# A change to a kernel

A Trainium2 kernel in Tile. Each change is traced through the code before it is run; then its result is given, and at the end why.

## The inputs

From the reference program:

~~~python
D_MODEL = 1024
BATCH = 1
SEQ = 512
DEPTH = 1
CHUNK = 64
D_MIX = D_MODEL
D_A = D_MIX // 2
D_B = D_MIX - D_A
H_A = 8
DH_A = D_A // H_A
H_B = 8
DH_B = D_B // H_B
SGU_BLOCK = 128
Q_BLOCK = 128
D_FF = 2816
N_SUB = 3
OFF_Z_A = 0
OFF_Q = 2 * D_A
OFF_K = OFF_Q + D_B
OFF_V = OFF_K + D_B
OFF_F = OFF_V + D_B
N_IN = OFF_F + H_B
EPS = 1e-6
NEG_INF = -1e30
kernel_name = 'hybrid_sgu_fox_macaron_block'
_first_inputs = setup_inputs
_narrow_inputs = setup_inputs
_drawn_inputs = setup_inputs
def setup_inputs(seed: int = 0) -> dict:
    key = jax.random.key(seed)
    ks = jax.random.split(key, 20)
    f32 = jnp.float32
    n = lambda k, shape, s: jax.random.normal(k, shape, f32) * s
    return {
        'x': n(ks[0], (BATCH, SEQ, D_MODEL), 1.0),
        'c': n(ks[1], (BATCH, D_MODEL), 1.0),
        'w_ada': n(ks[2], (DEPTH, D_MODEL, N_SUB * 3 * D_MODEL), 0.1 * D_MODEL ** -0.5),
        'b_ada': n(ks[3], (DEPTH, N_SUB * 3 * D_MODEL), 0.01),
        'norm_pre_g': 1.0 + n(ks[4], (DEPTH, N_SUB, D_MODEL), 0.02),
        'norm_post_g': 1.0 + n(ks[5], (DEPTH, N_SUB, D_MODEL), 0.02),
        'ffn_w_gate': n(ks[6], (DEPTH, 2, D_MODEL, D_FF), D_MODEL ** -0.5),
        'ffn_w_up': n(ks[7], (DEPTH, 2, D_MODEL, D_FF), D_MODEL ** -0.5),
        'ffn_w_down': n(ks[8], (DEPTH, 2, D_FF, D_MODEL), D_FF ** -0.5),
        'w_in': n(ks[9], (DEPTH, D_MODEL, N_IN), D_MODEL ** -0.5),
        'sgu_ln_g': 1.0 + n(ks[10], (DEPTH, D_A), 0.02),
        'sgu_ln_b': n(ks[11], (DEPTH, D_A), 0.02),
        'sgu_w': n(ks[12], (DEPTH, H_A, SGU_BLOCK, SGU_BLOCK), SGU_BLOCK ** -0.5),
        'sgu_b': 1.0 + n(ks[13], (DEPTH, H_A, SGU_BLOCK), 0.02),
        'fox_b_f': 2.0 + n(ks[14], (DEPTH, H_B), 0.5),
        'gnorm_a_g': 1.0 + n(ks[15], (DEPTH, D_A), 0.02),
        'gnorm_b_g': 1.0 + n(ks[16], (DEPTH, D_B), 0.02),
        'w_out': n(ks[17], (DEPTH, D_MIX, D_MODEL), D_MIX ** -0.5),
    }
def setup_inputs(seed=0):
    import zlib
    import numpy as np
    out = dict(_first_inputs(seed))
    spreads = {}
    factors = {'norm_post_g': 2.973,
     'sgu_ln_g': 8.0,
     'sgu_ln_b': 8.0,
     'sgu_b': 7.465,
     'gnorm_a_g': 5.815,
     'gnorm_b_g': 5.674}
    for name, (base, spread) in spreads.items():
        noise = np.random.default_rng([zlib.crc32(name.encode()), seed]).standard_normal(out[name].shape)
        drawn = base * np.exp(spread * noise) if base else spread * noise
        out[name] = __import__('jax').numpy.asarray(drawn.astype(out[name].dtype))
    for name, factor in factors.items():
        out[name] = (out[name] * factor).astype(out[name].dtype)
    return out
def setup_inputs(seed=0):
    out = dict(_narrow_inputs(seed))
    wider = {'sgu_ln_g': 6.95, 'sgu_ln_b': 6.8, 'sgu_b': 6.5, 'gnorm_a_g': 4.9, 'gnorm_b_g': 4.91}
    for name, times in wider.items():
        mean = out[name].mean()
        out[name] = (mean + times * (out[name] - mean)).astype(out[name].dtype)
    return out
def setup_inputs(seed=0):
    import zlib
    import numpy as np
    out = dict(_drawn_inputs(seed))
    spreads = {}
    factors = {}
    for name, (base, spread) in spreads.items():
        noise = np.random.default_rng([zlib.crc32(name.encode()), seed]).standard_normal(out[name].shape)
        drawn = base * np.exp(spread * noise) if base else spread * noise
        out[name] = __import__('jax').numpy.asarray(drawn.astype(out[name].dtype))
    for name, factor in factors.items():
        out[name] = (out[name] * factor).astype(out[name].dtype)
    return out
~~~

## The kernel

This version passes the check below. Parts that the changes do not touch are left out, as marked.

~~~python
from contextlib import ExitStack
import numpy as np
import concourse.bass as bass
import concourse.tile as tile
from concourse import mybir
from concourse._compat import with_exitstack
F32 = mybir.dt.float32
F32R = mybir.dt.float32r
BF16 = mybir.dt.bfloat16
I32 = mybir.dt.int32
AF = mybir.ActivationFunctionType
ALU = mybir.AluOpType
AX = mybir.AxisListType
P = 128
D = 1024
KT = D // P
T = 512
TT = T // P
HT = T // 2
FF = 2816
NF = FF // P
GROUPS = (range(0, 7), range(7, 14), range(14, 22))
NH = 8
DH = 64
NVF = NH * (DH + 1)
EPS = 1e-6
AHEAD = 2
LAG = 1
MM = 1 / 2400
FILL = (1.45, 1.0)
NDVE = 4
FIRST_K = {
# ... lines 33 to 41 left out
WSLOT = 1040
GSLOT = 1024
HALVES = (slice(0, HT), slice(HT, T))
ALL = slice(0, T)
C_GPRE, C_GPOST, C_BADA, C_C, C_GA, C_GB, C_BS = 0, 24, 48, 120, 128, 132, 136
NCOL = 144
@with_exitstack
def kernel_body(ctx: ExitStack, tc: tile.TileContext, a: dict, out: bass.AP):
    nc = tc.nc
    PSUM = bass.MemoryType.PSUM
    cst = ctx.enter_context(tc.tile_pool(name="cst", bufs=1))
    xp = ctx.enter_context(tc.tile_pool(name="xp", bufs=4))
    hp_ = ctx.enter_context(tc.tile_pool(name="hp", bufs=8))
    yp_ = ctx.enter_context(tc.tile_pool(name="yp", bufs=4))
    wp = ctx.enter_context(tc.tile_pool(name="wp", bufs=8))
    rp = ctx.enter_context(tc.tile_pool(name="rp", bufs=2))
    t2p = ctx.enter_context(tc.tile_pool(name="t2p", bufs=4))
    c1p = ctx.enter_context(tc.tile_pool(name="c1p", bufs=1))
    smp = ctx.enter_context(tc.tile_pool(name="smp", bufs=2))
    ps_mm = ctx.enter_context(tc.tile_pool(name="ps_mm", bufs=6, space=PSUM))
    ps_ax = ctx.enter_context(tc.tile_pool(name="ps_ax", bufs=2, space=PSUM))
    def xtile(shape, dt, name):
        return xp.tile(shape, dt, tag="x", name=name)
    def htile(shape, dt, name):
        return hp_.tile(shape, dt, tag="h", name=name)
    def ytl(shape, dt, name):
        return yp_.tile(shape, dt, tag="y", name=name)
    def wtile(shape, dt, name):
        return wp.tile(shape, dt, tag="w", name=name)
    def t2(name, dt=F32):
        return t2p.tile([P, T], dt, tag="t2", name=name)
    def c1(name, dt=F32):
        return c1p.tile([P, HT], dt, tag="c1", name=name, bufs=5)
    def psmm(name):
        return ps_mm.tile([P, T], F32, tag="mm", name=name)
    def psax(name):
        return ps_ax.tile([P, T], F32, tag="ax", name=name)
    cols = cst.tile([P, NCOL], F32, name="cols")
    nc.sync.dma_start(cols, a["cols"])
    k128 = cst.tile([P, 3 * P], F32, name="k128")
    nc.sync.dma_start(k128, a["k128"])
    ident, fold, ones_d = (k128[:, i * P : (i + 1) * P] for i in range(3))
    eps_col = cst.tile([P, 1], F32, name="eps_col")
    nc.vector.memset(eps_col, EPS)
    x = []
    for k in range(KT):
        xk = cst.tile([P, T], F32, name=f"x{k}", tag=f"x{k}")
        nc.sync.dma_start(xk, a["xT"][:, k, :])
        x.append(xk)
    one_col = cst.tile([P, 1], F32, name="one_col")
    nc.vector.memset(one_col, 1.0)
    side = []
    def beside(gen):
        th = [gen, 0.0]
        side.append(th)
        return th
    def tick(us):
        for th in list(side):
            th[1] += us
            while th[1] > 0:
                step = next(th[0], None)
                if step is None:
                    side.remove(th)
                    break
                th[1] -= step
    def finish_side(th):
        for _ in th[0]:
            pass
        if th in side:
            side.remove(th)
    loads = []
    def expect(src, width):
        loads.append((src, width))
    arrived = []
    def load_next():
        if loads:
            src, width = loads.pop(0)
            raw = rp.tile([P, 2 * WSLOT], F32, tag="raw", name="raw")
            nc.sync.dma_start(raw[:, :width], src)
            arrived.append(raw)
    class Pair:
        def __init__(self, n):
            self.n, self.raw, self.u, self.done = n, arrived.pop(0), [None, None], 0
        def hi(self, j, alloc=None):
            w = [P, 2, WSLOT] if alloc is None else [P, 2, D]
            self.u[j] = (alloc or wtile)(w, F32R, "wu")
            nc.scalar.copy(self.u[j][:, 0, : self.n], self.raw[:, j * self.n : (j + 1) * self.n])
        def lo(self, j, eng=None):
            u, n = self.u[j], self.n
            (eng or nc.vector).tensor_sub(u[:, 1, :n], self.raw[:, j * n : (j + 1) * n], u[:, 0, :n].bitcast(F32))
            self.done += 1
            if self.done == 2:
                load_next()
    def pair(n, eng=None, alloc=None):
        p = Pair(n)
        for j in range(2):
            p.hi(j, alloc)
            p.lo(j, eng)
        return p.u
    def mm3(ps, lh, ll, rh, rl, start, stop):
        nc.tensor.matmul(ps, lhsT=lh, rhs=rh, start=start, stop=False)
        nc.tensor.matmul(ps, lhsT=lh, rhs=rl, start=False, stop=False)
        nc.tensor.matmul(ps, lhsT=ll, rhs=rh, start=False, stop=stop)
        return 3 * ps.shape[-1] * MM
    def rsqrt_col(dst, ms, shape, tag, scale=1.0):
        m, w, q, r = (smp.tile(shape, F32, tag=f"{tag}{i}", name=f"rs{i}") for i in range(4))
        nc.vector.tensor_scalar(m, ms, scale, EPS, op0=ALU.mult, op1=ALU.add)
        nc.vector.tensor_scalar(w.bitcast(I32), m.bitcast(I32), -0.5, float(0x5F3759DF), op0=ALU.mult, op1=ALU.add)
        nc.vector.tensor_mul(q, w, w)
        nc.vector.tensor_mul(q, q, m)
        nc.vector.tensor_scalar(r, q, 0.37551878, -1.2521337, op0=ALU.mult, op1=ALU.add)
        nc.vector.tensor_mul(q, q, r)
        nc.vector.scalar_tensor_tensor(w, q, 1.8766152, w, op0=ALU.add, op1=ALU.mult)
        nc.vector.scalar_tensor_tensor(q, w, -0.5, w, op0=ALU.mult, op1=ALU.mult)
        nc.vector.tensor_mul(q, q, m)
        nc.vector.scalar_tensor_tensor(dst, q, 1.5, w, op0=ALU.add, op1=ALU.mult)
    def rsqrt_row(ms, scale=1.0, gap=()):
        r = c1p.tile([P, HT], F32, tag="rstd", name="rstd", bufs=2)
        w, q = c1("rsw"), c1("rsq")
        nc.scalar.activation(w, ms, AF.Abs_reciprocal_sqrt, bias=eps_col, scale=scale)
        for g in gap:
            g()
        nc.vector.scalar_tensor_tensor(q, w, -0.5 * scale, w, op0=ALU.mult, op1=ALU.mult)
        nc.vector.scalar_tensor_tensor(q, ms, EPS / scale, q, op0=ALU.add, op1=ALU.mult)
        nc.vector.scalar_tensor_tensor(r, q, 1.5, w, op0=ALU.add, op1=ALU.mult)
        return r
    class SumSq:
        def __init__(self):
            self.acc = c1p.tile([P, HT], F32, tag="ssum", name="ssum", bufs=2)
            self.first = True
        def add(self, src, eng=nc.gpsimd):
            if self.first:
                nc.scalar.activation(self.acc, src, AF.Square)
                self.first = False
            else:
                sq = c1("sq")
                nc.scalar.activation(sq, src, AF.Square)
                eng.tensor_add(self.acc, self.acc, sq)
    sc = cst.tile([P, KT], F32, name="sc")
    nc.scalar.activation(sc, cols[:, C_C : C_C + KT], AF.Silu)
    mod = cst.tile([P, 9 * KT], F32, name="mod")
    G1 = [cst.tile([P, KT], F32, name=f"G1_{i}") for i in range(3)]
    G2 = [cst.tile([P, KT], F32, name=f"G2_{i}") for i in range(3)]
    def mod_load(kt):
        raws = []
        for i in range(2):
            raw = htile([P, 2, KT // 2, P], F32, "mraw0")
            src = a["w_ada"][0:2, kt, :, i * D // 2 : (i + 1) * D // 2]
            nc.sync.dma_start(raw, src.rearrange("j p (k n) -> p j k n", n=P))
            raws.append(raw)
        return raws
    def mod_first(kt, raws):
        work = ytl([P, 4, 2, P], F32, "mwork")
        acc = work[:, 0]
        for k in range(KT):
            src, by = raws[k // 4][:, :, k % 4, :], sc[:, k : k + 1]
            if k == 0:
                nc.vector.tensor_scalar(acc, src, by, None, op0=ALU.mult)
            elif k < NDVE:
                nc.vector.scalar_tensor_tensor(acc, src, by, acc, op0=ALU.mult, op1=ALU.add)
            else:
                pr = work[:, 1 + (k - NDVE) % 3]
                nc.scalar.activation(pr, src, AF.Copy, scale=by)
                if k > NDVE:
                    nc.gpsimd.tensor_add(pr, pr, work[:, 1 + (k - NDVE - 1) % 3])
                if k == KT - 1:
                    nc.gpsimd.tensor_add(acc, acc, pr)
        return acc
    def mod_sum(kt, acc):
        ps = psax("ps_mod")
        for j in range(2):
            nc.tensor.matmul(ps[:, j : j + 1], lhsT=acc[:, j], rhs=one_col, start=True, stop=True)
        for j in range(2):
            m = j * KT + kt
            nc.vector.tensor_add(mod[:, m : m + 1], ps[:, j : j + 1], cols[:, C_BADA + m : C_BADA + m + 1])
        mod_scale(0, slice(kt, kt + 1))
    red = {}
    def mod_load_late(j, kt, spare):
        raw = htile([P, D], F32, "mrawh") if spare else rp.tile([P, D], F32, tag="mraw", name="mraw", bufs=1)
        nc.sync.dma_start(raw, a["w_ada"][j, kt])
        return j, kt, raw
    def mod_late(j, kt, raw):
        rv = raw.rearrange("p (k n) -> p k n", k=KT)
        acc = c1p.tile([P, P], F32, tag="macc", name="macc", bufs=2)
        nc.vector.tensor_scalar(acc, rv[:, 0, :], sc[:, 0:1], None, op0=ALU.mult)
        for k in range(1, KT):
            yield 1
            nc.vector.scalar_tensor_tensor(acc, rv[:, k, :], sc[:, k : k + 1], acc, op0=ALU.mult, op1=ALU.add)
        yield 1
        tr = c1p.tile([P, P], F32, tag="mtr", name="mtr", bufs=2)
        nc.vector.transpose(tr, acc)
        yield 1
        if kt == 0:
            red[j] = smp.tile([P, 4 * KT], F32, tag="mred", name="mred")
        nc.vector.reduce_sum(red[j][:, 4 * kt : 4 * kt + 4], tr.rearrange("p (b r) -> p b r", r=32), axis=AX.X)
    def mod_fold(j):
        ps = psax("ps_mod")
        nc.tensor.matmul(ps[:, : 4 * KT], lhsT=fold, rhs=red[j], start=True, stop=True)
        for b in range(4):
            q = slice(32 * b, 32 * b + 32)
            src = ps[q, : 4 * KT].rearrange("p (t b) -> p t b", b=4)[:, :, b]
            nc.vector.tensor_add(mod[q, j * KT : (j + 1) * KT], src, cols[q, C_BADA + j * KT : C_BADA + (j + 1) * KT])
        if j % 3 == 2:
            mod_gate(j // 3)
        elif j % 3 == 1:
            mod_scale(j // 3, slice(0, KT))
    def mod_scale(i, ks):
        j = (3 * i + 1) * KT
        nc.vector.scalar_tensor_tensor(
            G1[i][:, ks], mod[:, j + ks.start : j + ks.stop], 1.0, cols[:, C_GPRE + i * KT + ks.start : C_GPRE + i * KT + ks.stop],
            op0=ALU.add, op1=ALU.mult)
    def mod_gate(i):
        j = (3 * i + 2) * KT
        nc.vector.scalar_tensor_tensor(
            G2[i], mod[:, j : j + KT], 1.0, cols[:, C_GPOST + i * KT : C_GPOST + (i + 1) * KT], op0=ALU.add, op1=ALU.mult)
        if i != 1:
            nc.vector.tensor_scalar(G2[i], G2[i], 0.5, None, op0=ALU.mult)
    xm = [None] * KT
    def shift(i, k):
        return mod[:, 3 * i * KT + k : 3 * i * KT + k + 1]
    def row_rstd(ssum, scale=1.0, gap=()):
        ps = psax("ps_stat")
        nc.tensor.matmul(ps[:, :HT], lhsT=ones_d, rhs=ssum, start=True, stop=True)
        return rsqrt_row(ps[:, :HT], scale, gap)
    def finish(i, cs, ysl, ss, gaps=((), ())):
        yield 1.6
        r = row_rstd(ss.acc, 1.0, gaps[0])
        yield 2.2
        ss2 = SumSq()
        z = [None] * KT
        for k in range(KT + 1):
            if k < KT:
                z[k] = c1("z")
                nc.vector.scalar_tensor_tensor(z[k], ysl(k, cs), G2[i][:, k : k + 1], r, op0=ALU.mult, op1=ALU.mult)
            if k:
                xs = x[k - 1][:, cs]
                nc.vector.tensor_add(xs, xs, z[k - 1])
                ss2.add(xs, nc.vector if k == KT else nc.gpsimd)
                yield 1.0
        yield 1.8
        r = row_rstd(ss2.acc, 1.0, gaps[1])
        yield 2.4
        yield from modulate(i + 1, cs, r)
    made = {}
    def need(th, i, cs, k):
        while made.get((i, cs.start), 0) <= k:
            next(th[0])
    def modulate(i, cs, rstd):
        t = [None] * KT
        for k in range(KT + 2):
            if k < KT:
                if cs.start == 0 and k % 2 == 0:
                    xmt = xtile([P, 2, 2, T], F32R, f"xm{k}")
                    xm[k], xm[k + 1] = xmt[:, 0], xmt[:, 1]
                t[k] = c1("xt")
                nc.vector.scalar_tensor_tensor(t[k], x[k][:, cs], G1[i][:, k : k + 1], rstd, op0=ALU.mult, op1=ALU.mult)
                nc.scalar.activation(xm[k][:, 0, cs], t[k], AF.Identity, bias=shift(i, k))
            if k >= 2:
                nc.vector.scalar_tensor_tensor(xm[k - 2][:, 1, cs], t[k - 2], shift(i, k - 2),
                                               xm[k - 2][:, 0, cs].bitcast(F32), op0=ALU.add, op1=ALU.subtract)
                made[i, cs.start] = k - 1
                yield 1.2
    def finish_last(cs, ysl, ss):
        yield 1.3
        r = row_rstd(ss.acc)
        yield 2.0
        z = [None] * KT
        for k in range(KT + 1):
            if k < KT:
                z[k] = c1("z")
                nc.vector.scalar_tensor_tensor(z[k], ysl(k, cs), G2[2][:, k : k + 1], r, op0=ALU.mult, op1=ALU.mult)
            if k:
                xs = x[k - 1][:, cs]
                nc.vector.tensor_add(xs, xs, z[k - 1])
                nc.sync.dma_start(out[:, k - 1, cs], xs)
                yield 0.8
    def warm(func):
        nc.scalar.activation(smp.tile([P, 1], F32, tag="warm", name="warm"), eps_col, func)
    def ffn(s, i, nskew, begun, units, behind, hook, half_done):
        h = [None] * NF
        ytile = {}
        def ysl(m, cs):
            return ytile[m // 2][:, m % 2, cs]
        def gate_up(fs, cs, th=None):
# ... lines 326 to 328 left out
            for ks in [(k,) for k in range(KT)] if th else [range(KT)]:
                if th:
                    need(th, i, cs, ks[0])
                for f, e in runs:
                    u = units[f][e]
                    for k in ks:
                        c = slice(k * P, (k + 1) * P)
                        w = mm3(ps[f][e][:, :n], u[:, 0, c], u[:, 1, c], xm[k][:, 0, cs], xm[k][:, 1, cs], k == 0, k == KT - 1)
                        if not th and k % 4 == 3:
                            tick(4 * w)
                if th:
                    tick(len(runs) * w)
            return ps
        def activate(f, ps, cs, mods=None):
            pg, pu = ps
            n = cs.stop - cs.start
            if h[f] is None:
                h[f] = htile([P, 2, T], F32R, f"h{f}")
            sg = t2("sg")[:, :n]
            nc.scalar.activation(sg, pg[:, :n], AF.Silu)
            nc.vector.tensor_mul(sg, sg, pu[:, :n])
            nc.scalar.copy(h[f][:, 0, cs], sg)
            if mods:
                mods()
            nc.vector.tensor_sub(h[f][:, 1, cs], sg, h[f][:, 0, cs].bitcast(F32))
        order = [o for o in ffn_order() if o[0] not in units]
        def ahead():
            if order:
                key, n = order.pop(0)
                units[key] = pair(n)
        if begun:
            ahead()
            between(0, True)
        for g, fs in enumerate(GROUPS):
            fs = list(fs)
            sk = fs[:nskew] if g == 0 else []
            for c, cs in enumerate(HALVES if sk else ()):
                for f in sk[::2]:
                    both = gate_up([f, f + 1], cs, behind[c] if f == 0 else None)
                    if f == 0:
                        finish_side(behind[c])
                    for e in (f, f + 1):
                        activate(e, both[e], cs)
                        if cs.start:
                            units.pop(e)
                            ahead()
            for f in fs[len(sk):]:
                more = lambda: between(2 if g < 2 else 1, g < 2)
                if f in begun:
                    activate(f, begun[f], ALL)
                else:
                    activate(f, gate_up([f], ALL)[f], ALL, more if f < fs[-1] else None)
                units.pop(f)
                ahead()
                if f == fs[-1]:
# ... lines 384 to 387 left out
            final = g == len(GROUPS) - 1
            for cs in HALVES if final else (ALL,):
                n = cs.stop - cs.start
                ss = SumSq() if final else None
                for m in range(KT):
                    u = units[g, m // 2 * 2][m % 2]
                    ps = psmm("pd")
                    for kk, f in enumerate(fs):
                        c = slice(kk * P, (kk + 1) * P)
                        w = mm3(ps[:, :n], u[:, 0, c], u[:, 1, c], h[f][:, 0, cs], h[f][:, 1, cs], kk == 0, kk == nk - 1)
                        if kk % 4 == 3:
                            tick(4 * w)
                    if g == 0:
                        if m % 2 == 0:
# ... lines 402 to 405 left out
                    if final:
                        ss.add(ysl(m, cs), nc.vector if m == KT - 1 else nc.gpsimd)
                        if i == 0 and cs.start:
                            hook(m)
                    else:
                        if m % 2 == 1:
                            ahead()
                            between(2, g == 0 or m < KT - 1)
                if final:
                    half_done(cs, ysl, ss)
    def ffn_order():
        for g, fs in enumerate(GROUPS):
            for f in fs:
                yield f, D
            for m in range(0, KT, 2):
                yield (g, m), len(fs) * P
    def expect_ffn(s):
        for key, n in ffn_order():
            expect(a["wgu"][s, key] if isinstance(key, int) else a[f"wd{key[0]}"][s, key[1] // 2], 2 * n)
# ... lines 425 to 441 left out
    for k in range(4):
        m0.append(mod_load(k))
        if k in (0, 2):
            load_next()
    first = {}
    ss0 = t2("ss0")
    for k in range(KT):
        sq = ss0 if k == 0 else t2("sq0")
        nc.scalar.activation(sq, x[k], AF.Square)
        if k:
            nc.vector.tensor_add(ss0, ss0, sq)
    ps0 = psax("ps_stat")
    nc.tensor.matmul(ps0, lhsT=ones_d, rhs=ss0, start=True, stop=True)
    acc0 = {0: mod_first(0, m0[0])}
    rs0 = [rsqrt_row(ps0[:, cs]) for cs in HALVES]
    pend = {}
    def first_matmuls(k):
        for f, (k0, k1) in FIRST_K[k]:
            if f not in pend:
                pend[f] = psmm("pg"), psmm("pu")
            for kk in range(k0, k1):
                for ps, u in zip(pend[f], first[f]):
                    c = slice(kk * P, (kk + 1) * P)
                    mm3(ps, u[:, 0, c], u[:, 1, c], xm[kk][:, 0, :], xm[kk][:, 1, :], kk == 0, kk == KT - 1)
    for k in range(KT):
        if k % 4 == 0:
            xr = wtile([P, 4, T], F32, "xr")
        for r, cs in zip(rs0, HALVES):
            nc.vector.tensor_mul(xr[:, k % 4, cs], x[k][:, cs], r)
        if k in (0, 3, 5):
            f = len(first)
            first[f] = pair(D, nc.gpsimd if f == 2 else None)
        if k + 4 < KT:
            m0.append(mod_load(k + 4))
        if k + 1 < KT:
            acc0[k + 1] = mod_first(k + 1, m0[k + 1])
# ... lines 478 to 482 left out
        t = t2("xt0")
        nc.scalar.activation(xm[k][:, 0, :], xr[:, k % 4, :], AF.Identity, scale=g, bias=shift(0, k))
        nc.scalar.activation(t, xr[:, k % 4, :], AF.Identity, scale=g, bias=shift(0, k))
        nc.vector.tensor_sub(xm[k][:, 1, :], t, xm[k][:, 0, :].bitcast(F32))
        if k:
            first_matmuls(k - 1)
    first_matmuls(KT - 1)
    late = [(j, kt) for j in (2, 4, 3, 5, 7, 6, 8) for kt in range(KT)]
    held, folds = [], []
    def between(n, spare=False):
        while folds and folds[0][1] >= LAG:
            mod_fold(folds.pop(0)[0])
        for f in folds:
            f[1] += 1
        if n and late and not held:
            held.append(mod_load_late(*late.pop(0), False))
        now, held[:n] = held[:n], []
        gens = [mod_late(*t) for t in now]
        while any([next(g, 0) for g in gens]):
            pass
        folds.extend([j, 0] for j, kt, raw in now if kt == KT - 1)
        while late and len(held) < 1 + spare:
            held.append(mod_load_late(*late.pop(0), len(held) == 1))
    pv = [None] * 4
    def mix_hi(j):
        if j % 2 == 0:
            pv[j // 2] = Pair(2 * NVF if j < 4 else 2 * T)
        pv[j // 2].hi(j % 2)
    def mix_lo(j, eng=None):
        pv[j // 2].lo(j % 2, eng)
    def first_hook(m):
        if m < 4:
            mix_hi(m)
        elif m < 6:
            mix_lo(m - 2, nc.gpsimd)
        else:
            mix_hi(m - 2)
    chain = []
    def first_half_done(cs, ysl, ss):
        if cs.start == 0:
            gaps = (), (lambda: mix_lo(0), lambda: mix_lo(1))
        else:
            gaps = (), ()
        chain.append(beside(finish(0, cs, ysl, ss, gaps)))
    ffn(0, 0, 0, pend, {f: None for f in pend}, None, first_hook, first_half_done)
    kb16 = cst.tile([P, 2 * P], BF16, name="kb16")
    nc.sync.dma_start(kb16, a["kb16"])
    id16, msk16 = kb16[:, 0:P], kb16[:, P : 2 * P]
    fb = cst.tile([P, NH], F32, name="fb")
    nc.sync.dma_start(fb, a["rows"][0:1, 2 * T : 2 * T + NH].partition_broadcast(P))
    vaug = [None] * TT
    flog = cst.tile([P, TT, NH], F32, name="flog")
    vt, ut = [None] * 2, [None] * 2
    def vsl(tt):
        return vt[tt // 2][:, tt % 2, :]
    def usl(tt):
        return ut[tt // 2][:, tt % 2, :]
    def do_vf(j, wvf):
        hw = NVF // 2
        runs = [(tt, hf) for tt in (2 * j, 2 * j + 1) for hf in range(2)]
        ps = {r: psmm("pvf") for r in runs}
        for k in range(KT):
            need(chain[j], 1, HALVES[j], k)
            w = wvf[k // 2]
            for tt, hf in runs:
                ts_ = slice(tt * P, (tt + 1) * P)
                c = slice((k % 2) * NVF + hf * hw, (k % 2) * NVF + (hf + 1) * hw)
                t = mm3(ps[tt, hf][:, :hw], xm[k][:, 0, ts_], xm[k][:, 1, ts_], w[:, 0, c], w[:, 1, c], k == 0, k == KT - 1)
            tick(4 * t)
        finish_side(chain[j])
        for tt in (2 * j, 2 * j + 1):
            vaug[tt] = htile([P, NH, 2 * DH], F32R, f"va{tt}")
        def evacuate():
            for tt, hf in runs:
# ... lines 557 to 559 left out
                for par in range(2):
                    dst = vaug[tt][:, 4 * hf + par : 4 * hf + 4 : 2, :]
                    hi, lo = (dst[:, :, 0:DH], dst[:, :, DH:]) if par == 0 else (dst[:, :, DH:], dst[:, :, 0:DH])
                    nc.scalar.copy(hi, src[:, par::2, 0:DH])
                    los.append((lo, src[:, par::2, 0:DH], hi))
                for lo, sv, hi in los:
                    nc.vector.tensor_sub(lo, sv, hi.bitcast(F32))
                yield 2.5
        return beside(evacuate())
    def zmm(wz, tt):
        ps = psmm("pz")
        ts_ = slice(tt * P, (tt + 1) * P)
        for k in range(KT):
            w = wz[k // 2]
            c = slice((k % 2) * T, (k % 2 + 1) * T)
            t = mm3(ps, xm[k][:, 0, ts_], xm[k][:, 1, ts_], w[:, 0, c], w[:, 1, c], k == 0, k == KT - 1)
            if k % 2 == 1:
                tick(2 * t)
        return ps
    def do_zu(tt, wz):
        ps = zmm(wz, tt)
        if tt % 2 == 0:
            ut[tt // 2] = htile([P, 2, T], F32, f"u{tt // 2}")
        nc.scalar.activation(usl(tt), ps, AF.Gelu_apprx_tanh)
    def spread(n, done, us):
        p = Pair(n)
        done.extend([p.u])
        for j in range(2):
            p.hi(j)
            p.lo(j)
            yield us
    def last_z_weights():
        mix_lo(4, nc.gpsimd)
        mix_lo(5, nc.gpsimd)
        yield 6.0
        for j in (6, 7):
            mix_hi(j)
            yield 0.5
        for j in (6, 7):
            mix_lo(j)
            yield 1.5
    th = beside(last_z_weights())
    wvf = pv[0].u + pv[1].u
    thv = do_vf(0, wvf)
    finish_side(th)
    wzu = pv[2].u + pv[3].u
    for tt in (0, 1):
        do_zu(tt, wzu)
    finish_side(thv)
    thv = do_vf(1, wvf)
    lnr = ytl([P, 2, T], F32, "lnr")
    nc.sync.dma_start(lnr[:, 0, :], a["rows"][0:1, 0:T].partition_broadcast(P))
    nc.sync.dma_start(lnr[:, 1, :], a["rows"][0:1, T : 2 * T].partition_broadcast(P))
    got = []
    def zv_weights():
        for i in range(2):
            yield from spread(2 * T, got, 2.3)
    th = beside(zv_weights())
    for tt in (2, 3):
        do_zu(tt, wzu)
    finish_side(th)
    finish_side(thv)
    wzv = got[0] + got[1]
    wsh = ytl([P, NH, P], F32R, "wsh")
    wsl = ytl([P, NH, P], F32R, "wsl")
    tri = t2("tri", F32R)
    sel = cst.tile([P, NH], F32R, name="sel")
    wqk = {}
    def mixer_weights():
        yield 2.0
        p = Pair(D)
        wqk[0] = p.u
        for j in range(2):
            p.hi(j)
            p.lo(j)
            yield 2.5
        wsr = arrived.pop(0)
        wsv = wsr[:, : NH * P].rearrange("p (h i) -> p h i", h=NH)
        nc.gpsimd.memset(wsv[64:128, :, 0:64], 0.0)
        nc.scalar.copy(wsh, wsv)
        nc.gpsimd.tensor_sub(wsl, wsv, wsh.bitcast(F32))
        load_next()
        yield 5.0
        traw = arrived.pop(0)
        nc.scalar.copy(tri, traw[:, 0:T])
        nc.scalar.copy(sel, traw[:, T : T + NH])
        load_next()
        yield 0.1
    vsplit = []
    def norm_v(j):
        if not vsplit:
            vsplit.extend(wtile([P, TT, T], F32R, n) for n in ("vh", "vl"))
        vh, vl = vsplit
        r = smp.tile([P, 2], F32, tag="vr", name="vr")
        rsqrt_col(r, ag[j][:, :, 1], [P, 2], "vrs")
        yield 2.0
        for i in range(2):
            v = vsl(2 * j + i)
            nc.vector.tensor_scalar(v, v, ag[j][:, i, 0:1], r[:, i : i + 1], op0=ALU.subtract, op1=ALU.mult)
            nc.gpsimd.tensor_mul(v, v, lnr[:, 0, :])
            nc.gpsimd.tensor_add(v, v, lnr[:, 1, :])
        yield 3.0
        for i in range(2):
            v, tt = vsl(2 * j + i), 2 * j + i
            nc.scalar.copy(vh[:, tt, :], v)
            nc.vector.tensor_sub(vl[:, tt, :], v, vh[:, tt, :].bitcast(F32))
            yield 2.6
    thw = beside(mixer_weights())
    ag, norms = [None] * 2, []
    for tt in range(TT):
        ps = zmm(wzv, tt)
        if tt % 2 == 0:
            vt[tt // 2] = htile([P, 2, T], F32, f"vt{tt // 2}")
            ag[tt // 2] = smp.tile([P, 2, 2], F32, tag="ag", name="ag")
        nc.scalar.activation(vsl(tt), ps, AF.Gelu_apprx_tanh)
        st = smp.tile([P, 6], F32, tag="bn", name="bn")
        nc.vector.bn_stats(st, vsl(tt))
        nc.vector.bn_aggr(ag[tt // 2][:, tt % 2, :], st)
        if tt % 2 == 1:
            norms.append(beside(norm_v(tt // 2)))
        between(tt < 2)
    finish_side(thw)
    cum = cst.tile([P, T], F32R, name="cum")
    nc.gpsimd.memset(cum.bitcast(F32), 0.0)
    def gates():
        fv = flog.rearrange("p t h -> p (t h)")
        fab = smp.tile([P, TT * NH], F32, tag="fab", name="fab", bufs=1)
        nc.vector.scalar_tensor_tensor(fab, fv, -1.0, fv, op0=ALU.mult, op1=ALU.max)
        nc.scalar.activation(fab, fab, AF.Exp, scale=-1.0)
        nc.scalar.activation(fab, fab, AF.Ln, bias=one_col)
        yield 4.0
        nc.vector.scalar_tensor_tensor(fv, fv, 0.0, fab, op0=ALU.min, op1=ALU.subtract)
        lf = smp.tile([P, TT, 2, NH], F32R, tag="lf", name="lf", bufs=1)
# ... lines 693 to 696 left out
        for tt in range(TT):
# ... lines 698 to 704 left out
    projected = []
    def project_qk(hp):
        d = wtile([P, 2, 2, T], F32R, f"qk{hp}")
        qk.append((d[:, 0], d[:, 1]))
        last = hp == NH // 2 - 1
        for i, scale in enumerate((0.125, 1.0)):
            w = wqk[hp][i]
            ps = psmm("pqk")
            for k in range(KT):
                c = slice(k * P, (k + 1) * P)
                t = mm3(ps, w[:, 0, c], w[:, 1, c], xm[k][:, 0, :], xm[k][:, 1, :], k == 0, k == KT - 1)
                if last and i == 1 and k % 2 == 1:
                    if k % 4 == 1:
                        p = Pair(D)
                        wo[0, k // 4] = p.u
                    p.hi(k // 2 % 2, xtile)
                    p.lo(k // 2 % 2, nc.gpsimd)
                yield t
            nc.scalar.activation(d[:, i, 0, :], ps, AF.Copy, scale=scale)
            nc.vector.scalar_tensor_tensor(d[:, i, 1, :], ps, scale, d[:, i, 0, :].bitcast(F32), op0=ALU.mult, op1=ALU.subtract)
            if not last:
                if i == 0:
                    p = Pair(D)
                    wqk[hp + 1] = p.u
                p.hi(i)
                p.lo(i, nc.gpsimd)
        projected.append(hp)
    def scores(h, qb):
        q, k_ = qk[h // 2]
# ... lines 734 to 737 left out
        ps = psmm("ps_s")
# ... lines 739 to 741 left out
        nmx = smp.tile([P, 1], F32, tag="nmx", name="nmx", bufs=4)
        nc.vector.tensor_reduce(nmx, ps[:, :nk], axis=AX.X, op=ALU.max, negate=True)
        p = t2("p")
        den = smp.tile([P, 1], F32, tag="den", name="den", bufs=4)
        nc.scalar.activation(p[:, :nk], ps[:, :nk], AF.Exp, bias=nmx, accum_out=den)
        tick(t * 4 / 3)
        return p, den
    def normalise(qb, p, den):
        nk = (qb + 1) * P
        nc.vector.reciprocal(den, den)
        nc.vector.tensor_scalar(p[:, :nk], p[:, :nk], den, None, op0=ALU.mult)
    COLS = [{}, {}]
# ... lines 754 to 758 left out
    def transpose_p(h, qb, p):
# ... lines 760 to 769 left out
        ps = psax("ps_t")
# ... lines 771 to 776 left out
        for b0, b1 in runs:
# ... lines 778 to 780 left out
            nc.vector.tensor_sub(t[:, 1, cols_, :], pv_[:, b0:b1, :], t[:, 0, cols_, :].bitcast(F32))
        tick((qb + 1) * 0.107)
    ypt = [None] * 2
    ssb = [None, None]
    def ypl(hp):
        return ypt[hp // 2][:, hp % 2, :]
    def values(hp, c):
        cs = HALVES[c]
        if hp % 2 == 0 and c == 0:
            ypt[hp // 2] = ytl([P, 2, T], F32, f"yp{hp // 2}")
        todo = []
        for h in (2 * hp, 2 * hp + 1):
            t = pt[hp, 0][:, h % 2] if c == 0 else pt[h, 1]
            rows = slice(h % 2 * DH, (h % 2 + 1) * DH)
            other = slice((1 - h % 2) * DH, (2 - h % 2) * DH)
            ps = psmm("ps_y")
            for kb in range(2 * c + 2):
                q0 = max(kb, 2 * c)
                c0, n = COLS[c][kb, q0], 2 * c + 2 - q0
                for j in range(2):
                    nc.tensor.matmul(ps[:, (q0 - 2 * c) * P : HT], lhsT=vaug[kb][:, h, :], rhs=t[:, j, c0 : c0 + n, :],
                                     start=kb == 0 and j == 0, stop=kb == 2 * c + 1 and j == 1)
            yield 0.3
            yo = c1("yo")
            nc.scalar.copy(yo[rows], ps[other, :HT])
            todo.append((rows, ps, yo))
        yield 0.7
        for rows, ps, yo in todo:
            nc.vector.tensor_add(ypl(hp)[rows, cs], ps[rows, :HT], yo[rows])
        yield 0.7
        if hp == 0:
            ssb[c] = c1p.tile([P, HT], F32, tag="ssum", name="ssb", bufs=2)
            nc.scalar.activation(ssb[c], ypl(hp)[:, cs], AF.Square)
        else:
            sq = c1("sqb")
            nc.scalar.activation(sq, ypl(hp)[:, cs], AF.Square)
            (nc.gpsimd if hp < NH // 2 - 1 else nc.vector).tensor_add(ssb[c], ssb[c], sq)
        if hp == NH // 2 - 1:
            yield from norm_b(c)
    ya = []
    ra = smp.tile([P, TT], F32, tag="ra", name="ra", bufs=1)
    def spatial():
        vh, vl = vsplit
        for h in range(NH):
            hs = slice(h * DH, (h + 1) * DH)
            ps = psmm("pgt")
            t = mm3(ps[:, :HT], wsh[:, h, :], wsl[:, h, :], vh[:, :, hs], vl[:, :, hs], True, True)
            for j in range(2):
                uv = ut[j][:, :, hs]
                g = ps[:, j * P : (j + 1) * P].rearrange("p (n c) -> p n c", n=2)
                nc.vector.scalar_tensor_tensor(uv, g, cols[:, C_BS + h : C_BS + h + 1], uv, op0=ALU.add, op1=ALU.mult)
            yield t
    def spatial_norm():
        sa = smp.tile([P, TT], F32, tag="sa", name="sa", bufs=1)
        for tt in range(TT):
            nc.scalar.activation(t2("sqa"), usl(tt), AF.Square, accum_out=sa[:, tt : tt + 1])
            yield 1.5
        rsqrt_col(ra, sa, [P, TT], "ars", 1.0 / 512)
        yield 2.5
        for tt in range(TT):
            nc.vector.tensor_scalar(usl(tt), usl(tt), ra[:, tt : tt + 1], None, op0=ALU.mult)
            yield 1.5
    def spatial_turn():
        finish_side(thn)
        for ct in range(4):
            ps = psmm("pyt")
            for tt in range(TT):
                nc.tensor.transpose(ps[:, tt * P : (tt + 1) * P], usl(tt)[:, ct * P : (ct + 1) * P], ident)
            y_ = htile([P, 2, T], F32R, f"ya{ct}")
            gcol = cols[:, C_GA + ct : C_GA + ct + 1]
            nc.scalar.activation(y_[:, 0, :], ps, AF.Identity, scale=gcol)
            nc.vector.scalar_tensor_tensor(y_[:, 1, :], ps, gcol, y_[:, 0, :].bitcast(F32), op0=ALU.mult, op1=ALU.subtract)
            ya.append(y_)
            yield 0.43
    yt = [[None] * 2, [None] * 2]
    yb = [None] * 2
    vals = {}
    def ysl2(m, cs):
        return yt[0 if cs.start == 0 else 1][m // 4][:, m % 4, :]
    def out_mm(ps, m, j, c, start, stop):
        w = wo[j, m // 4][m % 4 // 2]
        for k in range(4):
            o = slice((m % 2) * T + k * P, (m % 2) * T + (k + 1) * P)
            s = ya[k][:, :, HALVES[c]] if j == 0 else yb[c][k]
            t = mm3(ps, w[:, 0, o], w[:, 1, o], s[:, 0], s[:, 1], start and k == 0, stop and k == 3)
        return 4 * t
    def out_first(ss):
        for m in range(KT):
            if m % 2 == 0:
                ps = ps_mm.tile([P, 2, HT], F32, tag="mm", name="po")
            t = out_mm(ps[:, m % 2], m, 0, 0, True, True)
            if m % 4 == 0:
                yt[0][m // 4] = ytl([P, 4, HT], F32, f"ya{m // 4}")
            if m % 2 == 1:
                nc.scalar.copy(yt[0][m // 4][:, m % 4 - 1 : m % 4 + 1, :], ps)
            yield t
        while (NH // 2 - 1, 0) not in vals:
            yield 0.1
        finish_side(vals[NH // 2 - 1, 0])
        for m in range(KT):
            ps = psmm("po")
            t = out_mm(ps[:, :HT], m, 1, 0, True, True)
            nc.vector.tensor_add(ysl2(m, HALVES[0]), ysl2(m, HALVES[0]), ps[:, :HT])
            ss.add(ysl2(m, HALVES[0]))
            yield t
    def norm_b(c):
        cs = HALVES[c]
        if c == 0:
            d = wtile([P, NH // 2, 2, HT], F32R, "yba")
            yb[c] = [d[:, hp] for hp in range(NH // 2)]
        else:
            ds = [htile([P, 2, 2, HT], F32R, "ybb") for _ in range(2)]
            yb[c] = [ds[hp // 2][:, hp % 2] for hp in range(NH // 2)]
        yield 0.8
        r = row_rstd(ssb[c], 2.0)
        yield 2.0
        for hp in range(NH // 2):
            t = c1("ybt")
            nc.vector.scalar_tensor_tensor(t, ypl(hp)[:, cs], cols[:, C_GB + hp : C_GB + hp + 1], r, op0=ALU.mult, op1=ALU.mult)
            nc.scalar.copy(yb[c][hp][:, 0], t)
            nc.vector.tensor_sub(yb[c][hp][:, 1], t, yb[c][hp][:, 0].bitcast(F32))
            yield 1.0
    def wo_weights():
        for i in range(2):
            p = Pair(D)
            wo[1, i] = p.u
            for j in range(2):
                p.hi(j)
                p.lo(j, nc.gpsimd)
                yield 3.0
    th = beside(gates())
    for t in project_qk(0):
        tick(t)
    finish_side(th)
    for n in norms:
        finish_side(n)
    for t in spatial():
        tick(t)
    thn = beside(spatial_norm())
    owed = 0.0
    def run_fill(us):
        nonlocal owed
        owed += us
        while owed > 0:
            t = next(fill, None)
            if t is None:
                owed = 0.0
                break
            tick(t)
            owed -= t
    def chained(*gens):
        for g in gens:
            yield from g
    order = []
    for hp in range(NH // 2):
        order += [(2 * hp + e, 2 * c + b) for c in range(2) for b in range(2) for e in range(2)]
    done, due = {}, []
    sso = SumSq()
    fill = chained(project_qk(1), spatial_turn(), project_qk(2), project_qk(3), out_first(sso))
    for i in range(len(order) + AHEAD + 1):
        if i < len(order):
            h, qb = order[i]
            while h // 2 not in projected:
                tick(next(fill))
            if i == 24:
                beside(wo_weights())
            p, den = scores(h, qb)
            run_fill(FILL[i // 24] / 2)
            normalise(qb, p, den)
            done[i] = h, qb, p
        for h, qb in due:
            vals[h // 2, qb // 2] = beside(values(h // 2, qb // 2))
            tick((2 * (qb // 2) + 1.5) * 0.43)
        due = []
        if AHEAD <= i < len(order) + AHEAD:
            h, qb, p = done.pop(i - AHEAD)
            transpose_p(h, qb, p)
            if h % 2 == 1 and qb % 2 == 1:
                due.append((h, qb))
        run_fill(FILL[i // 24] / 2)
    for t in fill:
        tick(t)
    nxt = []
    def next_pair():
        nxt.append(Pair(D))
    def half_gaps(f, j):
        return (lambda: nxt[f].lo(j),)
    th = beside(finish(1, HALVES[0], ysl2, sso))
    next_pair()
    for j in range(2):
# ... lines 971 to 974 left out
    for m in range(KT):
        if m % 2 == 0:
            po.append(ps_mm.tile([P, 2, HT], F32, tag="mm", name="po"))
        tick(out_mm(po[m // 2][:, m % 2], m, 0, 1, m % 2 == 0, False))
        if m in (1, 3):
            nxt[1].hi(m // 2)
        if m == 5:
            nxt[1].lo(0, nc.gpsimd)
    finish_side(vals[NH // 2 - 1, 1])
    ss = SumSq()
    for m in range(KT):
        t = out_mm(po[m // 2][:, m % 2], m, 1, 1, False, m % 2 == 1)
        tick(t)
        if m % 4 == 0:
            yt[1][m // 4] = ytl([P, 4, HT], F32, f"yb{m // 4}")
        if m % 2 == 1:
            nc.scalar.copy(yt[1][m // 4][:, m % 4 - 1 : m % 4 + 1, :], po[m // 2])
            for e in (m - 1, m):
                ss.add(ysl2(e, HALVES[1]))
        if m == 1:
            nxt[1].lo(1, nc.gpsimd)
        if m == 3:
            next_pair()
        if m in (3, 5):
            nxt[2].hi(m // 2 - 1)
    last = beside(finish(1, HALVES[1], ysl2, ss, ((), ())))
    def second_weights():
        nxt[2].lo(0, nc.gpsimd)
        nxt[2].lo(1, nc.gpsimd)
        yield 4.0
        next_pair()
        units2[3] = nxt[3].u
        for j in range(2):
            nxt[3].hi(j)
            yield 0.8
        for j in range(2):
            nxt[3].lo(j)
            yield 1.5
    units2 = {f: p.u for f, p in enumerate(nxt)}
    units2[3] = None
    beside(second_weights())
    def second_half_done(cs, ysl, ss):
        th = beside(finish_last(cs, ysl, ss))
        if cs.start:
            finish_side(th)
    ffn(1, 2, 4, {}, units2, (th, last), None, second_half_done)
def _layout(inp):
# ... lines 1022 to 1071 left out
def kernel(**inputs):
    import concourse.bacc as bacc
    from concourse.bass_utils import run_bass_kernel_spmd
    nc = bacc.Bacc("TRN2", target_bir_lowering=False, num_devices=1)
    arrays = {**_layout(inputs), **_constants()}
    aps = {
        n: nc.dram_tensor(n, v.shape, mybir.dt.from_np(v.dtype), kind="ExternalInput").ap() for n, v in arrays.items()
    }
    out = nc.dram_tensor("outT", (P, KT, T), F32, kind="ExternalOutput").ap()
# ... lines 1081 to 1086 left out
~~~

## The check

Each version is built for the chip and then run in the instruction-level simulator with its race detector on. The run must end, and the outputs must be finite and agree with the reference within bounds. A version can fail by a data race, a semaphore race, a deadlock, NaN or inf, wrong values, a read of memory that it has not written, or a refusal by the build. The simulator fills memory that was never written with NaN and refuses most reads of bytes that still belong to an earlier tile. Tile gives a tile its slot at its first write; tiles of one tag take their slots in the order in which the code first writes them, while other ready work may be reordered; a deadlock over slots is found when the kernel is built.

## Change 1, to the kernel above

~~~diff
--- before.py
+++ after.py
@@ -155,10 +155,11 @@
         nc.vector.scalar_tensor_tensor(q, w, -0.5, w, op0=ALU.mult, op1=ALU.mult)
         nc.vector.tensor_mul(q, q, m)
         nc.vector.scalar_tensor_tensor(dst, q, 1.5, w, op0=ALU.add, op1=ALU.mult)
-    def rsqrt_row(ms, scale=1.0, gap=()):
+    def rsqrt_row(ms, scale=1.0, load=0.0, gap=()):
         r = c1p.tile([P, HT], F32, tag="rstd", name="rstd", bufs=2)
         w, q = c1("rsw"), c1("rsq")
         nc.scalar.activation(w, ms, AF.Abs_reciprocal_sqrt, bias=eps_col, scale=scale)
+        yield 0.4 + load
         for g in gap:
             g()
         nc.vector.scalar_tensor_tensor(q, w, -0.5 * scale, w, op0=ALU.mult, op1=ALU.mult)
@@ -259,14 +260,15 @@
     xm = [None] * KT
     def shift(i, k):
         return mod[:, 3 * i * KT + k : 3 * i * KT + k + 1]
-    def row_rstd(ssum, scale=1.0, gap=()):
+    def row_rstd(ssum, scale=1.0, load=0.0, gap=()):
         ps = psax("ps_stat")
         nc.tensor.matmul(ps[:, :HT], lhsT=ones_d, rhs=ssum, start=True, stop=True)
-        return rsqrt_row(ps[:, :HT], scale, gap)
+        yield 0.5
+        return (yield from rsqrt_row(ps[:, :HT], scale, load, gap))
     def finish(i, cs, ysl, ss, gaps=((), ())):
         yield 1.6
-        r = row_rstd(ss.acc, 1.0, gaps[0])
-        yield 2.2
+        r = yield from row_rstd(ss.acc, gap=gaps[0])
+        yield 1.2
         ss2 = SumSq()
         z = [None] * KT
         for k in range(KT + 1):
@@ -279,8 +281,8 @@
                 ss2.add(xs, nc.vector if k == KT else nc.gpsimd)
                 yield 1.0
         yield 1.8
-        r = row_rstd(ss2.acc, 1.0, gaps[1])
-        yield 2.4
+        r = yield from row_rstd(ss2.acc, gap=gaps[1])
+        yield 1.2
         yield from modulate(i + 1, cs, r)
     made = {}
     def need(th, i, cs, k):
@@ -303,8 +305,8 @@
                 yield 1.2
     def finish_last(cs, ysl, ss):
         yield 1.3
-        r = row_rstd(ss.acc)
-        yield 2.0
+        r = yield from row_rstd(ss.acc)
+        yield 1.0
         z = [None] * KT
         for k in range(KT + 1):
             if k < KT:
@@ -453,7 +455,12 @@
     ps0 = psax("ps_stat")
     nc.tensor.matmul(ps0, lhsT=ones_d, rhs=ss0, start=True, stop=True)
     acc0 = {0: mod_first(0, m0[0])}
-    rs0 = [rsqrt_row(ps0[:, cs]) for cs in HALVES]
+    rs0 = []
+    def first_rstd():
+        for cs in HALVES:
+            rs0.append((yield from rsqrt_row(ps0[:, cs])))
+    for _ in first_rstd():
+        pass
     pend = {}
     def first_matmuls(k):
         for f, (k0, k1) in FIRST_K[k]:
@@ -617,6 +624,7 @@
     th = beside(zv_weights())
     for tt in (2, 3):
         do_zu(tt, wzu)
+        between(1)
     finish_side(th)
     finish_side(thv)
     wzv = got[0] + got[1]
@@ -664,6 +672,8 @@
             nc.scalar.copy(vh[:, tt, :], v)
             nc.vector.tensor_sub(vl[:, tt, :], v, vh[:, tt, :].bitcast(F32))
             yield 2.6
+    while folds:
+        mod_fold(folds.pop(0)[0])
     thw = beside(mixer_weights())
     ag, norms = [None] * 2, []
     for tt in range(TT):
@@ -677,7 +687,6 @@
         nc.vector.bn_aggr(ag[tt // 2][:, tt % 2, :], st)
         if tt % 2 == 1:
             norms.append(beside(norm_v(tt // 2)))
-        between(tt < 2)
     finish_side(thw)
     cum = cst.tile([P, T], F32R, name="cum")
     nc.gpsimd.memset(cum.bitcast(F32), 0.0)
@@ -800,11 +809,11 @@
                 for j in range(2):
                     nc.tensor.matmul(ps[:, (q0 - 2 * c) * P : HT], lhsT=vaug[kb][:, h, :], rhs=t[:, j, c0 : c0 + n, :],
                                      start=kb == 0 and j == 0, stop=kb == 2 * c + 1 and j == 1)
-            yield 0.3
+            yield 0.1
             yo = c1("yo")
             nc.scalar.copy(yo[rows], ps[other, :HT])
             todo.append((rows, ps, yo))
-        yield 0.7
+        yield 0.3
         for rows, ps, yo in todo:
             nc.vector.tensor_add(ypl(hp)[rows, cs], ps[rows, :HT], yo[rows])
         yield 0.7
@@ -830,6 +839,7 @@
                 g = ps[:, j * P : (j + 1) * P].rearrange("p (n c) -> p n c", n=2)
                 nc.vector.scalar_tensor_tensor(uv, g, cols[:, C_BS + h : C_BS + h + 1], uv, op0=ALU.add, op1=ALU.mult)
             yield t
+        norms.append(beside(spatial_norm()))
     def spatial_norm():
         sa = smp.tile([P, TT], F32, tag="sa", name="sa", bufs=1)
         for tt in range(TT):
@@ -841,7 +851,7 @@
             nc.vector.tensor_scalar(usl(tt), usl(tt), ra[:, tt : tt + 1], None, op0=ALU.mult)
             yield 1.5
     def spatial_turn():
-        finish_side(thn)
+        finish_side(norms[-1])
         for ct in range(4):
             ps = psmm("pyt")
             for tt in range(TT):
@@ -892,8 +902,8 @@
             ds = [htile([P, 2, 2, HT], F32R, "ybb") for _ in range(2)]
             yb[c] = [ds[hp // 2][:, hp % 2] for hp in range(NH // 2)]
         yield 0.8
-        r = row_rstd(ssb[c], 2.0)
-        yield 2.0
+        r = yield from row_rstd(ssb[c], 2.0, 1.3 * (1 - c))
+        yield 1.0
         for hp in range(NH // 2):
             t = c1("ybt")
             nc.vector.scalar_tensor_tensor(t, ypl(hp)[:, cs], cols[:, C_GB + hp : C_GB + hp + 1], r, op0=ALU.mult, op1=ALU.mult)
@@ -914,9 +924,6 @@
     finish_side(th)
     for n in norms:
         finish_side(n)
-    for t in spatial():
-        tick(t)
-    thn = beside(spatial_norm())
     owed = 0.0
     def run_fill(us):
         nonlocal owed
@@ -936,7 +943,7 @@
         order += [(2 * hp + e, 2 * c + b) for c in range(2) for b in range(2) for e in range(2)]
     done, due = {}, []
     sso = SumSq()
-    fill = chained(project_qk(1), spatial_turn(), project_qk(2), project_qk(3), out_first(sso))
+    fill = chained(spatial(), project_qk(1), spatial_turn(), project_qk(2), project_qk(3), out_first(sso))
     for i in range(len(order) + AHEAD + 1):
         if i < len(order):
             h, qb = order[i]
~~~

### Trace

**Step 1. The hunks, in diff order.**
- `rsqrt_row` becomes a generator with a `load` argument, and yields between the ACT write of `w` and the DVE steps. It touches tags `c1` (5 slots) and `rstd` (2).
- `row_rstd` becomes a generator and yields 0.5 after the `ps_stat` matmul. It touches tag `ax` (2 PSUM banks).
- `finish`, `finish_last` and `norm_b` use `yield from`, with retimed yields.
- `rs0` is filled by draining `first_rstd`.
- `between(1)` is added after `do_zu` for tt 2 and 3, a drain of `folds` is added, and `between(tt < 2)` leaves the z loop.
- `values` has shorter yields.
- `spatial` becomes the first part of `fill`. `spatial_norm` starts at its end, and `norms[-1]` replaces `thn`.

**Step 2. Calls and names.** `row_rstd(ssb[c], 2.0, 1.3 * (1 - c))` binds scale 2.0 and load 1.3 or 0. `rsqrt_row(ps[:, :HT], scale, load, gap)` matches the new signature. The printed callers `finish` (twice), `finish_last` and `norm_b` all use `yield from`. `first_rstd` is drained by `for _ in first_rstd(): pass`, so `rs0` holds two tiles before `zip(rs0, HALVES)`, and the instructions come in their former order. No `thn` is left in the printed lines. The arithmetic is untouched.

**Step 3. Can `ax` run out?** A `ps_stat` is now held over two yields, so its reader comes later in the code. Two held banks plus a third `ax` tile written in between would be a cycle. Who else writes `ax`? `mod_fold` and `transpose_p` do, among others.
- ffn(0): the chains run during the final group's halves, `do_vf` and the `do_zu` calls for tt 0 and 1. The printed final branch calls `hook`, not `between`, and `do_vf` and `zmm` use `psmm`. Both chains have ended by `finish_side(chain[j])` before the new `between(1)`.
- Attention: `norm_b(0)` starts from `values(3, 0)`, made at i = 30 (`order[27]` is (7,1), transposed at 29). It holds one bank while transposes 29, 30 and 31 run at i = 31, 32 and 33. The printed tick of `transpose_p` stands after its reads, so the other bank cycles.
- `values(3, 1)` starts at i = 34, after the last transpose. `out_first` ends `norm_b(0)` by `finish_side(vals[NH // 2 - 1, 0])` before `finish(1, HALVES[0])` begins. So `norm_b(1)` and that finish hold two banks at most.
- ffn(1): `th` and `last` may each hold one. `finish_side(behind[c])` ends both inside the skewed loop, which has no `between`. The two `finish_last` chains also make two.

No third writer falls inside a window with two held.

**Step 4. Can `c1` (five slots) run out?** `w` is held over a yield, while `q` gets its slot only when written afterwards. Modulate keeps two `t` at rest and three inside a step. A chain in the z loop keeps one `z` at rest, then has two `z`, or one `z` and one `sq`, because `tensor_add(xs, xs, z[k - 1])` frees the old one first. In the rsqrt part it has `w`, then `w` and `q`. Two chains thus stay at five or fewer. During attention, `norm_b(0)`'s `w`, two `yo` of `values(3, 1)` and a passing `sqb` would make four even if all were held together. At the end, two `yo` at rest beside a finish step are also within five. No wait closes on itself.

**Step 5. `rstd` and `ssum`, two slots each.** `r` is first written at the end of `rsqrt_row`, so the earlier `tile()` call holds nothing. At most two chains are live, and a chain's second `r` follows the last read of its first. For `ssum`, the stats matmul that frees an accumulator still precedes the chain's `ss2` write. `ssb[0]` is freed by `norm_b(0)` before `sso`'s first write in the second loop of `out_first`, and `ssb[1]` by `norm_b(1)` before the later `ss` is written.

**Step 6. The gap callbacks.** Chain 0 now reaches `mix_lo(0)` after about 1.6+0.5+0.4+1.2+8+1.8+0.5+0.4 = 14.4, against 13.6. The second half ticks 2.56 per m, so both land in m = 5, after `mix_hi(0)` and `mix_hi(1)` at hooks 0 and 1. Hook 6 pops a Pair, and hook 5's `mix_lo(3)` alone supplies a `load_next`. The arrival queue is never empty there.

**Step 7. The modulation columns.** Formerly the z loop ran `between` with n = 1, 1, 0, 0: two columns consumed, then folds through `LAG`. Now two `between(1)` calls consume the same two, and `while folds: mod_fold(folds.pop(0)[0])` folds whatever waits. Each `red[j]` is complete when its entry is appended, at `kt == KT - 1`. Readers `G2[1]`, `G1[2]` and `shift(2, k)` come much later. The exact count in ffn(0) lies partly in omitted lines, but the total consumed here is equal.

**Step 8. `spatial` inside `fill`.** `vh` and `vl` are complete, because every `norms` entry is finished before the loop, and `wsh`/`wsl` are made by `finish_side(thw)`. Each trip costs 3·256/2400 = 0.32. `run_fill(0.725)` takes 3 trips, then 2 at i = 0; at i = 1 it takes 2, then the eighth. So it ends at i = 1, before the first `transpose_p` at i = 2, and precedes `project_qk(1)`. These `w` tiles keep their write order: two `wqk[0]`, `vh`, `vl`, `qk0` and two `wqk[1]` make seven of eight.

Each trip reads its PSUM tile before the yield. PSUM and `u` dependencies are tracked by name.

**Step 9. `norms[-1]`.** `spatial` appends its thread when exhausted, still inside `chained`, so it precedes `spatial_turn`. `finish_side` is called from the fill, not from a side generator, so no generator re-enters itself. `sqa` needs one `t2` slot beside three live `p` tiles: four of four, and it has no reader. `spatial_turn` moves a little later, and `ya2` still needs a `u` slot freed by the ct = 3 transposes. Those need only a PSUM slot, of which there are six. The tile tag inside `transpose_p` is omitted, so nothing is claimed about it.

**Step 10. A later `fill` at the end.** Spatial 2.56, three projections of 10.24 and the turn give about 35.0 before `out_first`, against 34.8 of fill by i = 24. The `while h // 2 not in projected` loop forces the rest, so `wo[0]` Pairs are popped before `wo_weights` starts. `out_first`'s first loop costs 10.24, so `wo[1, 1]` is read only after many ticks; attention ticks add to the 12 that `wo_weights` needs. The key exists in time.

**Step 11. Weighing.** The riskiest new access is the `ps_stat` read after yields. It is closed by `finish_side` on the chains and by the final transpose preceding `values(3, 1)`. Numerics, names and slot orders hold in the printed lines. What remains is a slot cycle in omitted lines; the forecast is a pass.

Verdict before the run: it passes the check (chance of passing: 83 in 100).

### Result

The version passed the check.

## Why change 1 passed

A near version read memory that it had not written, or went out of bounds:

~~~text
RuntimeError: Attempt to read data for sbuf tensor mod_114 (id: 19) accessed memory that's uninitialized
~~~

From that version to this one (the hunks that bear on the fault; 7 others are left out):

~~~diff
--- before.py
+++ after.py
@@ -666,5 +673,6 @@
             nc.vector.tensor_sub(vl[:, tt, :], v, vh[:, tt, :].bitcast(F32))
             yield 2.6
-    between(0)
+    while folds:
+        mod_fold(folds.pop(0)[0])
     thw = beside(mixer_weights())
     ag, norms = [None] * 2, []
~~~

The break was nearest at the modulation folds. The z loop used to call `between(tt < 2)` four times, with n = 1, 1, 0, 0; now two `between(1)` calls consume the same two columns. `between` folds only entries that satisfy `folds[0][1] >= LAG`, ages the rest by one, and appends new entries at age 0. With `LAG = 1`, an entry appended by the second call is aged by the next call and folded only by the one after. The old loop's two trailing calls did exactly that.

The near version had a single `between(0)`, which only ages such an entry. The printed code shows no further `between` before `modulate` reads `shift(2, k)`, that is `mod[:, 48 + k]`, j = 6. The message names `mod`, neither G1 nor G2. In `late`, j = 6 ends at the 48th column, after 5 and 7. The printed calls of the first `ffn`, with three units begun, give 41 columns and the two new calls 2; the other five likely lie in left-out lines.

`while folds: mod_fold(folds.pop(0)[0])` ignores age, so nothing stays queued. The deciding rule, every `mod` column written before it is read, comes from the check and the message; the ageing rule is in the code.

On a chip. No chip run of this version is shown, and a pass in the simulator leaves that open.

The trace in hindsight. The forecast was right. Step 7 decided it: it named the drain, the completeness of `red[j]` and the later readers, `shift(2, k)` among them. It did not work out that one ageing call would have been too few, and Step 11 named the `ps_stat` read as riskiest instead.

Step 10 is false at "the 12 that `wo_weights` needs": the last `p.hi(j)` runs after three yields of 3.0, so 9.0; the fourth yield only follows it. Its comparison of 35.0 with 34.8 also misses that `while h // 2 not in projected` forces about 1.7 of fill at i = 8 and 16 without charging `owed`, so the third projection is done by i = 24 and the loop has nothing left to force there. Its conclusions stand.

Step 3's list of `ax` writers leaves out `mod_sum`, which takes a `psax` tile for the j = 0 and 1 columns of the opening; its call is in left-out lines. Its list of transposes run while `norm_b(0)` holds its bank depends on the tick in `scores`, partly left out. Steps 3, 7 and 9 rested in part on left-out lines. The pass settles the doubts about slot cycles for this build.

To carry over. When calls to a routine that delays work by an age counter are moved or removed, count the calls left after the last item is queued and check that they flush it before its first reader; an unconditional drain removes that count.
